# A change to a kernel

A Trainium2 kernel in raw Bass. Each change is traced through the code before it is run; then its result is given, and at the end why.

## The inputs

From the reference program:

~~~python
D_MODEL = 1024
BATCH = 1
SEQ = 256
DEPTH = 1
SSD_INNER = 2 * D_MODEL
SSD_HEAD_DIM = 64
SSD_HEADS = SSD_INNER // SSD_HEAD_DIM
SSD_GROUPS = 8
SSD_HEADS_PER_GROUP = SSD_HEADS // SSD_GROUPS
SSD_STATE = 128
SSD_CONV = 4
SSD_CHUNK = 128
SSD_CONV_DIM = SSD_INNER + 2 * SSD_GROUPS * SSD_STATE
SC_WIDTH = D_MODEL
SC_KERNEL = 3
N_EXPERTS = 64
TOP_K = 8
N_EXPERT_GROUPS = 8
TOPK_EXPERT_GROUPS = 4
D_EXPERT = 256
ROUTED_SCALE = 2.5
MOE_BLOCK = 128
LN_EPS = 1e-5
RMS_EPS = 1e-5
ALPHA = (2.0 * DEPTH) ** 0.25
BETA = (8.0 * DEPTH) ** -0.25
_IN_SIZES = (SSD_INNER, SSD_CONV_DIM, SSD_HEADS, SC_WIDTH, SC_WIDTH, SC_WIDTH, D_MODEL, D_MODEL)
IN_COLS = int(sum(_IN_SIZES))
IN_SPLITS = [int(v) for v in np.cumsum(_IN_SIZES)[:-1]]
DEPTH_2 = 2
HEAD_DIM = 64
FOX_HEADS = 8
FOX_WIDTH = FOX_HEADS * HEAD_DIM
POOL_GROUPS = 4
POOL_WINDOWS = (2, 4, 8, 16)
POOL_WIDTH = D_MODEL - FOX_WIDTH
POOL_GROUP_DIM = POOL_WIDTH // POOL_GROUPS
Q_BLOCK = 128
DECAY_LORA = 64
def setup_inputs(seed=0):
    out = dict(first_inputs(seed))
    for name, value in second_inputs(seed + 1).items():
        if name != "x":
            out[name + "_2"] = value
    return out
def setup_inputs(seed=0):
    import zlib
    import numpy as np
    out = dict(_drawn_inputs(seed))
    spreads = {}
    factors = {'ssd_conv_b': 8.0,
     'ssd_D': 7.569,
     'ssd_norm_w': 2.861,
     'hy_q_gain_2': 4.024,
     'hy_k_gain_2': 4.089,
     'rw_k_k_2': 6.462,
     'rw_ln_b_2': 6.932}
    for name, (base, spread) in spreads.items():
        noise = np.random.default_rng([zlib.crc32(name.encode()), seed]).standard_normal(out[name].shape)
        drawn = base * np.exp(spread * noise) if base else spread * noise
        out[name] = __import__('jax').numpy.asarray(drawn.astype(out[name].dtype))
    for name, factor in factors.items():
        out[name] = (out[name] * factor).astype(out[name].dtype)
    return out
~~~

## The kernel

This version passes the check below. Parts that the changes do not touch are left out, as marked.

~~~python
from contextlib import ExitStack
import concourse.bass as bass
from concourse import mybir
F32 = mybir.dt.float32
F32R = mybir.dt.float32r
I32 = mybir.dt.int32
ALU = mybir.AluOpType
ACT = mybir.ActivationFunctionType
AX_X = mybir.AxisListType.X
P = 128
T = 256
NT = T // P
D = 1024
KC = D // P
INNER = 2 * D
HEADS = 32
GROUPS = 8
HPG = HEADS // GROUPS
HD = 64
# ... lines 20 to 30 left out
CH = 64
# ... lines 32 to 35 left out
EXP_M_HALF = 0.6065306597126334
SLOTS = 6
TW = 2048
BANKS = 8
R_BUFS = (3, 14)
TILE_STAGES = [("ada1", 8), ("z", 8), ("xbc", 16), ("sc", 12), ("gates", 8), ("sc_out", 4), ("gate1a", 2), ("gate1b", 2),
               ("ssd_out", 8),
               ("w_o", 4), ("ada2", 8), ("gate2", 4), ("moe", 3), ("hy_in", 10), ("hy_out", 4),
               ("ffn0", 3 * (D_FF // F_E)), ("rw_r", 4), ("rw_k", 4), ("rw_v", 4), ("rw_o", 4),
               ("ffn1", 3 * (D_FF // F_E))]
UNIT_STAGES = [("ada1", 8), ("h1T", 4), ("z", 8), ("dt", 3), ("xbc", 32), ("sc", 24), ("gates", 16), ("xsT", 8),
# ... lines 47 to 54 stand in the diff
    for name, n in stages:
        out[name] = at
        at += n
    out["end"] = at
    return out
def gate_up_tile(e, half):
    return (3 * e - 1 if e else 0) + half
def down_tile(e, last=False):
    return 3 * e + (2 if last else 4)
TILES = starts(TILE_STAGES)
UNITS = starts(UNIT_STAGES)
N_TILES = TILES["end"]
EXPERTS_BEFORE = {"moe": 0, "ffn0": 1, "ffn1": 1 + D_FF // F_E}
EXPERTS_OF = {"moe": 1, "ffn0": D_FF // F_E, "ffn1": D_FF // F_E}
SPLIT = ("z", "xbc", "sc", "gates", "ssd_out", "sc_out", "w_o", "moe", "hy_in", "hy_out", "ffn0", "rw_r", "rw_k", "rw_v", "rw_o", "ffn1")
ADA_ROWS = {"ada1": 0, "gate1a": 8, "gate1b": 10, "ada2": 12, "gate2": 20}
NEXT = {"ffn0": "rw_r"}
# ... lines 72 to 108 left out
def mu(kind, i, n=0):
# ... lines 110 to 165 left out
def rk(kind, q, i=0):
# ... lines 167 to 176 left out
def build(nc, a, out, dbg=None):
    with ExitStack() as ctx:
# ... lines 179 to 182 left out
        arena = ctx.enter_context(nc.sbuf_tensor("arena", [P, 16 * TW], F32))
# ... lines 184 to 187 left out
        small = ctx.enter_context(nc.sbuf_tensor("small", [P, 520], F32))
# ... lines 189 to 192 left out
        spare = ctx.enter_context(nc.sbuf_tensor("spare", [P, 2, TW], F32))
# ... lines 194 to 196 left out
        def sem(name):
            if name not in sems:
                sems[name] = ctx.enter_context(nc.semaphore(name))
            return sems[name]
        def buf(i, n=1):
            return arena[:, i * TW:(i + n) * TW]
        def rbuf(i, n=1):
            return arena_r[:, (i - R_BUFS[0]) * TW:(i - R_BUFS[0] + n) * TW]
        def tok(ap):
            return ap.rearrange("p (t n) -> p t n", t=NT)
        def feat(ap):
            return ap.rearrange("p (c t) -> p c t", t=T)
        def const(name, n=P):
            return cst[:, CONST[name]:CONST[name] + n]
        def heads(ap, w=HD):
            return ap.rearrange("p (h d) -> p h d", d=w)
        def spread(ap, n):
            return ap.unsqueeze(2).to_broadcast([ap.shape[0], ap.shape[1], n])
        def rows(ap, n):
            return ap.unsqueeze(1).to_broadcast([ap.shape[0], n, ap.shape[1]])
        small_at = starts([("c", 8), ("st", 24), ("mv", 4), ("ms", 2), ("sq", 32), ("rs", 32), ("dt", 64), ("dA", 64),
                           ("dec", 64), ("G", 2 * (EXPERTS + 1)), ("p2", 84), ("one", 1), ("warm", 1)])
        def sml(name, n, off=0):
            at = small_at[name] + off
            return small[:, at:at + n]
# ... lines 222 to 232 left out
        def pb(stage, i):
            return ps[:, bank(stage, i), :]
        def claim(pe, stage, i):
            if use(stage, i):
                pe.wait_ge(sem(f"ps_read{bank(stage, i)}"), use(stage, i))
        def filled(mm, stage, i):
            mm.then_inc(sem(f"ps_full{bank(stage, i)}"), 1)
        def full(eng, stage, i):
            eng.wait_ge(sem(f"ps_full{bank(stage, i)}"), use(stage, i) + 1)
        def read(ins, stage, i):
            ins.then_inc(sem(f"ps_read{bank(stage, i)}"), 1)
        def was_read(eng, stage, i):
            eng.wait_ge(sem(f"ps_read{bank(stage, i)}"), use(stage, i) + 1)
        def modulated(eng, stage, half):
            was_read(eng, stage, 4 * half + 3)
        def all_read(eng, stage, n):
            for i in range(max(0, n - BANKS), n):
                was_read(eng, stage, i)
        def units_in_bank(n, b):
            return (n - b + BANKS - 1) // BANKS
        def slot(stage, i):
            return (TILES[stage] + i) % SLOTS
        def loaded(pe, stage, i, rounds=0):
            pe.wait_ge(sem(f"w_loaded{slot(stage, i)}"), ((TILES[stage] + i) // SLOTS + 1 + rounds) * 16)
        def used(mm, stage, i):
            mm.then_inc(sem(f"w_used{slot(stage, i)}"), 1)
        def splits(stage, i, rounds=0):
# ... lines 260 to 274 left out
            def read(self, ins, stage, i):
                ins.then_inc(sem(f"ps_read{bank(stage, i)}"), 1)
                self.eng.wait_ge(sem(f"ps_read{bank(stage, i)}"), use(stage, i) + 1)
        for s in range(SLOTS):
            sem(f"w_loaded{s}")
            sem(f"w_used{s}")
# ... lines 281 to 285 left out
        hT = feat(buf(4))
# ... lines 287 to 289 left out
        stacked = buf(1)[:, D + 512:D + 512 + T]
# ... lines 291 to 296 left out
        b14, b15 = buf(14), buf(15)
# ... lines 298 to 318 left out
        rt_scores, biased, picked, gsel, part_no, unit = (pairs_of(b14[:, 128 * i:128 * (i + 1)]) for i in range(6))
# ... lines 320 to 367 left out
        hidT_hi, hidT_lo = (rbuf(5)[:, o:o + 512].rearrange("p (t n) -> p t n", t=NT) for o in (1024, 1536))
        hT_hi, hT_lo = feat(rbuf(4)), feat(rbuf(13))
        y_hi, y_lo = feat(rbuf(9, 2)), feat(rbuf(7, 2))
        scv_hi, scv_lo = feat(rbuf(5)), feat(rbuf(11))
        h1_lo = feat(rbuf(3))
        w_hi = [rbuf(i) for i in (9, 10, 11, 12, 7, 8)]
        high3 = [high[:, 0, :], high[:, 1, :], twin_r[:, :]]
        def hi_of(stage, i):
            return w_hi[slot(stage, i)] if stage in ("ffn0", "ffn1") else high3[(TILES[stage] + i) % 3]
        q_tok, k_tok = tok(buf(5)[:, 0:D]), tok(buf(5)[:, D:2 * D])
        v_tok, og = tok(buf(6)[:, 0:D]), tok(buf(6)[:, D:2 * D])
        u_tok = tok(buf(7)[:, 0:D])
        fgate = buf(8, 2)[:, 0:3 * D].rearrange("p (h n) -> p h n", n=3 * P)
        att_tok = tok(buf(9)[:, D:2 * D])
        qT, kTm = feat(buf(10)[:, 0:D]), feat(buf(10)[:, D:2 * D])
        att_l = buf(7)[:, D:2 * D].rearrange("p (s t n) -> p s t n", s=2, t=NT)
        att_p, att_pT = (buf(11)[:, 768 * i:768 * (i + 1)].rearrange("p (s n) -> p s n", s=2) for i in range(2))
        pooledT, catT = feat(buf(12)[:, 0:D]), feat(buf(13))
# ... lines 386 to 406 stand in the diff
        chunk_s = [ap.rearrange("p (h n) -> p h n", n=HD)
                   for ap in (buf(1)[:, D:D + 512], buf(1)[:, D + 512:2 * D], buf(8)[:, 0:512])]
        v_mean = sml("dt", 32)
        def by64(c):
            return slice(CH * c, CH * c + CH)
        def quad(q):
            return q // 2, range(4 * (q % 2), 4 * (q % 2) + 4), slice(512 * (q % 2), 512 * (q % 2) + 512)
        def p2(name, n, off=0):
            return sml("p2", n, P2[name] + off)
# ... lines 416 to 420 left out
        def _(sp):
            def tile(n):
                if n >= SLOTS:
                    sp.wait_ge(sem(f"w_used{n % SLOTS}"), n // SLOTS)
                sp.dma_start(ring[:, n % SLOTS, :], a["weights"][n]).then_inc(sem(f"w_loaded{n % SLOTS}"), 16)
# ... lines 426 to 442 left out
            if dbg:
                for i, (name, ap) in enumerate(dbg):
                    src = {"arena": arena[:], "small": small[:]}[name]
                    sp.dma_start(ap, src).then_inc(sem("dbg"), 16)
                    sp.wait_ge(sem("dbg"), 16 * (i + 1))
        @block.gpsimd
        def _(pool):
            def row(dst, src):
                return pool.dma_start(dst, src.to_broadcast([P, src.shape[1]]))
# ... lines 452 to 457 left out
            pool.dma_start(b15[:, 616:1128], a["router_w"]).then_inc(sem("params1_in"), 16)
            row(rows1, a["rows1"]).then_inc(sem("params1_in"), 16)
            pool.dma_start(sml("p2", 84), a["p2_params"]).then_inc(sem("params1_in"), 16)
# ... lines 461 to 506 left out
            row(buf(7), a["ln1"]).then_inc(sem("ln_in"), 16)
# ... lines 508 to 522 left out
            for s in (3, 4, 5):
                pool.wait_ge(sem(f"w_used{s}"), (TILES["hy_in"] - 1 - s) // SLOTS + 1)
# ... lines 525 to 557 left out
            row(buf(0), a["ln2"]).then_inc(sem("ln_in"), 16)
            pool.wait_ge(sem("combined"), STEPS)
            pool.dma_start(b15[:, 768:1024], a["f_w"]).then_inc(sem("hy_params_in"), 16)
            row(b15[:, 64:200], a["rows2"]).then_inc(sem("hy_params_in"), 16)
            pool.dma_start(b15[:, 256:768], a["pool_w"]).then_inc(sem("hy_params_in"), 16)
            pool.dma_start(b14, a["bands"]).then_inc(sem("hy_params_in"), 16)
            all_read(pool, "hy_out", 4)
            pool.dma_start(buf(0, 2)[:, 0:KC * 288], a["lora1"]).then_inc(sem("lora_in"), 16)
            pool.dma_start(buf(1)[:, 512:512 + D], a["lora2"]).then_inc(sem("lora_in"), 16)
# ... lines 567 to 577 stand in the diff
            clear(0)
            clear(1)
            full(pool, "rk", rk("n", 3, 0))
            full(pool, "rk", rk("n", 3, 1))
            row(buf(12), a["rw_ln"]).then_inc(sem("rw_ln_in"), 16)
            clear(2)
            clear(3)
            pool.wait_ge(sem("rw_ln_in"), 16)
            pool.wait_ge(sem("bonus"), 1)
            all_read(pool, "g2", 4)
            pool_step(pool.tensor_tensor(heads(buf(11)), heads(buf(10)), spread(sml("dec", 32), HD), ALU.mult))
            pool_step(pool.tensor_tensor(heads(buf(11)), heads(buf(11)), spread(v_mean, HD), ALU.add))
            pool_step(pool.tensor_tensor(tok(buf(11)), tok(buf(11)), rows(buf(12)[:, D:2 * D], NT), ALU.add))
            pool_step(pool.tensor_tensor(tok(buf(11)), tok(buf(11)), g_tok, ALU.mult))
            pool_step(pool.tensor_tensor(g_tok, g_tok, rows(buf(12)[:, 0:D], NT), ALU.mult), "y_parts")
# ... lines 593 to 595 left out
        def _(pe):
            late = []
            def carry(mm):
                if late:
                    mm.then_inc(sem(late.pop(0)), 1)
                return mm
            def used_late(stage, i):
                late.append(f"w_used{slot(stage, i)}")
            def split(stage, i, rounds=0):
                pe.wait_ge(sem(f"w_split{slot(stage, i)}"), splits(stage, i, rounds))
# ... lines 606 to 611 left out
            def product_tok(stage, lhs, unit, tile, ready=None):
                for t in range(NT):
                    claim(pe, stage, unit + t)
                for half in range(2):
                    if ready:
                        ready(half)
                    split(stage, tile + half)
                    for t in range(NT):
                        for k in range(4 * half, 4 * half + 4):
                            head, mm = three(pb(stage, unit + t), [part[:, k, tokens(t)] for part in lhs], stage,
                                             tile + half, slice((k % 4) * 512, (k % 4 + 1) * 512),
                                             k == 0, k == KC - 1)
                            if k == 4 * half and t == 0:
                                carry(head)
                        if half:
                            filled(mm, stage, unit + t)
                    if not half:
                        used(mm, stage, tile)
                used_late(stage, tile + 1)
# ... lines 631 to 650 left out
            def small_product(stage, unit, dst, pairs):
                claim(pe, stage, unit)
                for n, (lhs, rhs) in enumerate(pairs):
                    mm = pe.matmul(dst, lhs, rhs, start=(n == 0), stop=(n == len(pairs) - 1))
                    if n == 0 and len(pairs) > 1:
                        carry(mm)
                filled(mm, stage, unit)
# ... lines 658 to 695 left out
            def tokens(t):
                return slice(t * P, (t + 1) * P)
            def experts(stage):
# ... lines 699 to 741 left out
                def step(e, j, rounds=0, first=False, second=False):
                    warm = not first or before > 0
                    gate_up(e, j, rounds, 0, warm)
                    if not first:
                        turn_hidden(e - 1, 1, warm)
                        down(e - 1, down_tile(j - 1), rounds, 0, second, False)
                    gate_up(e, j, rounds, 1, warm)
                    turn_hidden(e, 0, warm)
                    if not first:
                        down(e - 1, down_tile(j - 1), rounds, 1, second, False)
# ... lines 752 to 775 left out
            def count_tokens():
# ... lines 777 to 784 left out
                for t in range(NT):
                    mm = pe.matmul(count_col, picked[:, t, :], ones[:, 0:1], start=(t == 0), stop=(t == NT - 1),
                                   skip_group_check=True)
                mm.then_inc(sem("slots"), 1)
            def rank_experts(k):
                if k == 2:
                    pe.wait_ge(sem("marks"), 2)
                    pe.matmul(rank_sums, ones[0:EXPERTS, :], ranked, start=True, stop=True,
                              skip_group_check=True).then_inc(sem("slots"), 1)
                if k == 4:
                    pe.wait_ge(sem("marks"), 3)
                    pe.matmul(upto_col, le[0:EXPERTS, 0:EXPERTS], extra, start=True, stop=True,
                              skip_group_check=True).then_inc(sem("slots"), 1)
                if k == 7:
# ... lines 799 to 801 left out
                    pe.matmul(owner_sums, ones[0:EXPERTS, :], owned, start=True, stop=True,
                              skip_group_check=True).then_inc(sem("slots"), 1)
            def routed():
# ... lines 805 to 861 left out
                def slot_table(dst, mark):
                    for q in range(16):
                        mm = pe.matmul(dst, token_mark[:, q, :], mark[:, q, :], start=(q == 0), stop=(q == 15),
                                       skip_group_check=True)
# ... lines 866 to 886 left out
            def partial(stage, u):
                claim(pe, stage, 2 * u)
                dst = pb(stage, 2 * u)
                for k in range(KC):
# ... lines 891 to 898 left out
                    if k == 3:
                        used(mm, stage, 2 * u)
                        for half in range(2):
                            r = ADA_ROWS[stage] + 2 * u + half
                            pe.matmul(dst[32 * half:32 * half + 32, 256 * half:256 * half + 256],
                                      ident[0:24, r:r + 1].to_broadcast([24, 32]), ada_bias, start=False, stop=False,
                                      skip_group_check=True)
# ... lines 906 to 924 left out
            def four_chunks(stage):
                def ready(half):
                    was_read(pe, stage, 2 * half)
                    was_read(pe, stage, 2 * half + 1)
# ... lines 929 to 956 left out
            for q in range(16):
# ... lines 958 to 967 left out
                filled(pe.matmul(pb("ssd", 4 * q + 2)[:, 0:256], ident, y_part[:, q % 2, :], start=False, stop=True,
                                 skip_group_check=True), "ssd", 4 * q + 2)
# ... lines 970 to 991 left out
            for j in range(8):
                split("ssd_out", j)
                feat_sum("ssd_out", j, j, (y_hi, y_lo), lambda k: slice(k * P, (k + 1) * P),
                         ready=None if j else lambda k: was_read(pe, "yT", k // 2))
# ... lines 996 to 1027 left out
            for i in range(4):
                src = (q_tok, k_tok)[i // 2]
# ... lines 1030 to 1067 left out
            all_read(pe, "pool", 4)
            for g in range(4):
                small_product("mix", g, pb("mix", g)[:, 0:T], [(pool_w[:, g, :], pooledT[:, g, :])])
# ... lines 1071 to 1073 left out
            all_read(pe, "attT", 2)
            for u in range(2):
                product_tok("hy_out", (hT_hi, hT_lo), 2 * u, 2 * u)
            pe.wait_ge(sem("scaled"), 7)
            turn_tile("f0T", 0)
            pe.wait_ge(sem("f0_ready"), 1)
            turn_tile("f0T", 1)
            all_read(pe, "f0T", 4)
            experts("ffn0")
            pe.wait_ge(sem("acc_read"), 4)
            pe.wait_ge(sem("scaled"), 8)
# ... lines 1085 to 1117 stand in the diff
                small_product("L", i, pb("L", i), [(const("cum"), logw[:, t, cols])])
            claim(pe, "PC", 0)
            for p in range(8):
                for t in range(NT):
# ... lines 1122 to 1127 stand in the diff
            pe.wait_ge(sem("rw_tilde"), 3)
# ... lines 1129 to 1134 stand in the diff
            tiles_of = ((0, 0), (1, 1), (0, 1), (1, 0))
            def unit(kind, q, i=0):
                claim(pe, "rk", rk(kind, q, i))
                return pb("rk", rk(kind, q, i))
            def products(q):
                t, pairs, _ = quad(q)
                for ii in range(2):
                    dst = [unit("ab", q, 2 * ii + j) for j in range(2)]
                    for i in range(2):
                        for n, side in enumerate((kTf, bTf)):
                            p, cols = pairs[2 * ii + i], slice((2 * i + n) * P, (2 * i + n + 1) * P)
                            for j, c in tiles_of:
# ... lines 1147 to 1149 left out
                                if i == n == 1 and j != c:
                                    filled(mm, "rk", rk("ab", q, 2 * ii + j))
# ... lines 1152 to 1225 left out
            def chain(c):
                t, at = c // 2, by64(c % 2)
                dst = unit("s", c)
                for h in range(RW_H):
                    p, j, cols = h // 2, h % 2, slice(h * HD, (h + 1) * HD)
                    out = dst[by64(j), p * HD:(p + 1) * HD]
                    pe.matmul(out, b_hat[at, t, cols], u_rw[at, t, cols], start=(p == 0), stop=False,
                              skip_group_check=True)
                    mm = pe.matmul(out, k_hat[at, t, cols], v_rw[at, t, cols], start=False, stop=(c == 0),
                                   skip_group_check=True)
# ... lines 1236 to 1307 left out
        def _(act):
# ... lines 1309 to 1312 left out
            def copy_units(stage, n, dst, func=ACT.Copy):
                for i in range(n):
                    full(act, stage, i)
                    step.read(fn(dst(i), pb(stage, i), func), stage, i)
# ... lines 1317 to 1323 left out
            def round_tile(stage, i, rounds=0, turn=False):
                loaded(act, stage, i, rounds)
                s = slot(stage, i)
                if turn or (stage not in ("ffn0", "ffn1", "moe") and i >= 3):
                    act.wait_ge(sem(f"w_used{slot(stage, i - 3)}"), (TILES[stage] + i - 3) // SLOTS + 1)
                fn(hi_of(stage, i), ring[:, s, :], ACT.Copy).then_inc(sem(f"w_hi{s}"), 1)
            def round_ahead(stage, u, n):
                for i in ((0, 1, 2) if u < 0 else (2 * u + 3, 2 * u + 4)):
                    if i < n:
                        round_tile(stage, i)
# ... lines 1334 to 1336 left out
            def hT_parts(stage, gain=None):
                for i in range(4):
                    full(act, stage, i)
                    if gain is None:
                        fn(rbuf(4)[:, i * 512:(i + 1) * 512], pb(stage, i), ACT.Copy).then_inc(sem("hT_hi"), 1)
# ... lines 1342 to 1348 left out
            def root(n, off=0):
                roots[0] += 1
                act.wait_ge(sem("root_asked"), roots[0])
                step(fn(sml("rs", n, off), sml("sq", n, off), ACT.Sqrt), "root_done")
            scales = [0]
            def centred_rows(t):
                scales[0] += 1
                act.wait_ge(sem("scale_ready"), scales[0])
                fn(x[:, t, :], x[:, t, :], ACT.Identity, bias=sml("ms", 1, t),
                   scale=sml("rs", 1, t)).then_inc(sem("scaled"), 1)
# ... lines 1359 to 1366 left out
            def warm(func):
                step(fn(sml("warm", 1), sml("one", 1), func))
            def experts(stage):
# ... lines 1370 to 1373 left out
                def hidden(e, t, warm=True):
# ... lines 1375 to 1377 left out
                    fn(hidT_hi[:, t, :], ps[:, 6 + t, 0:T], ACT.Copy).then_inc(sem(f"hidT_hi{t}"), 1)
# ... lines 1379 to 1405 left out
            def routed():
# ... lines 1407 to 1412 left out
                def y_rounded(i):
                    if i >= 2:
                        act.wait_ge(sem("combined"), i - 1)
                    for n in range(2):
                        full(act, "moe", mu("y", i, n))
                        fn(y_high[:, i % 2, n * 512:(n + 1) * 512], pb("moe", mu("y", i, n)),
                           ACT.Copy).then_inc(sem("y_high"), 1)
# ... lines 1420 to 1508 left out
            for q in range(16):
# ... lines 1510 to 1518 left out
                if q == 13:
                    was_read(act, "ssd", 4 * (GROUPS - 1) + 2)
                    fn(rbuf(5), buf(11), ACT.Copy).then_inc(sem("scv_hi"), 1)
# ... lines 1522 to 1539 left out
            for j in range(8):
                act.wait_ge(sem("merged"), j + 1)
                fn(hT_hi[:, j, :], ga[:, j, :], ACT.Copy).then_inc(sem("hi_w_o"), 1)
# ... lines 1543 to 1586 left out
            for i in range(10):
# ... lines 1588 to 1597 left out
                if i == 8:
                    act.wait_ge(sem(f"w_used{slot('hy_in', 7)}"), (TILES["hy_in"] + 7) // SLOTS + 1)
                    round_tile("hy_out", 0)
                    act.wait_ge(sem(f"w_used{slot('hy_in', 8)}"), (TILES["hy_in"] + 8) // SLOTS + 1)
# ... lines 1602 to 1630 left out
            fn(rbuf(4)[:, D:2 * D], buf(13)[:, D:2 * D], ACT.Copy).then_inc(sem("hi_catT"), 1)
            for i in range(2):
                full(act, "attT", i)
                fn(rbuf(4)[:, i * 512:(i + 1) * 512], pb("attT", i), ACT.Copy).then_inc(sem("hi_catT"), 1)
            round_tiles("hy_out", 2, 3)
            round_tiles("ffn0", 0, 1)
            root(1, 0)
            scaled_rows()
            root(1, 1)
            hT_parts("f0T", p2("ffn_norm", 8))
            experts("ffn0")
            root(1, 0)
            scaled_rows()
            root(1, 1)
            round_tile("rw_r", 2)
            scaled_feat("r0T", hT, p2("mix_norm", 8, 8))
            def round_variant(n):
# ... lines 1648 to 1693 stand in the diff
                full(act, "artT", i)
# ... lines 1695 to 1700 stand in the diff
                t, _, cols = quad(q)
                for dst, kind in ((u_rw, "z"), (yv, "y0")):
                    full(act, "rk", rk(kind, q))
                    copy_unit(dst[:, t, cols], kind, q)
            def level(q, lv):
                if lv < 5:
                    full(act, "rk", rk(f"x{lv}", q, 1 if 1 <= lv <= 3 else 0))
                    copy_unit(nq[:, q, :, :].rearrange("p h n -> p (h n)"), f"n{lv}", q)
                if lv == 0:
                    read(fn(mq[q][:, :, 1, :], heads(pb("rk", rk("x0", q))), ACT.Copy), "rk", rk("x0", q))
            def solved(q):
                t, _, cols = quad(q)
                for dst, kind in ((a_til, "at"), (u_rw, "u")):
# ... lines 1714 to 1752 left out
        def _(dve):
            step = Steps(dve, "dve_order")
            ts, tt, stt = dve.tensor_scalar, dve.tensor_tensor, dve.scalar_tensor_tensor
            M, A, S = ALU.mult, ALU.add, ALU.subtract
            roots = [0]
            def inverse_root(n, off=0):
                roots[0] += 1
                dve.wait_ge(sem("root_done"), roots[0])
                step(dve.reciprocal(sml("rs", n, off), sml("rs", n, off)))
# ... lines 1762 to 1825 left out
            def rest_of_tile(stage, i, rounds=0):
                s = slot(stage, i)
                dve.wait_ge(sem(f"w_hi{s}"), splits(stage, i, rounds))
                tt(ring_lo[:, s, :], ring[:, s, :], hi_of(stage, i).bitcast(F32), S).then_inc(sem(f"w_split{s}"), 1)
            def rest_ahead(stage, u, n):
                for i in ((0, 1, 2) if u < 0 else (2 * u + 3, 2 * u + 4)):
                    if i < n:
                        rest_of_tile(stage, i)
# ... lines 1834 to 1911 left out
            def experts(stage):
# ... lines 1913 to 1917 left out
                def hidden(e, t):
                    dve.wait_ge(sem(f"hidT_hi{t}"), before + e + 1)
                    tt(hidT_lo[:, t, :], ps[:, 6 + t, 0:T], hidT_hi[:, t, :].bitcast(F32), S).then_inc(sem(f"hidT{t}"), 1)
# ... lines 1921 to 1949 left out
            step(dve.tensor_copy(c_cols, spread(sml("sq", 8), 32)), "c_cols")
# ... lines 1951 to 2214 left out
            step(dve.tensor_reduce(sml("sq", 32), heads(buf(12)), AX_X, A))
# ... lines 2216 to 2224 left out
            def row_max(h):
# ... lines 2226 to 2228 left out
                src = pb("att", 3 * h)[:, 0:3 * P].rearrange("p (b n) -> p b n", n=P)
# ... lines 2230 to 2256 left out
            rest_of_tiles("ffn0", 0, 1)
# ... lines 2258 to 2268 left out
            def ffn(stage):
                experts(stage)
                for i in range(4):
                    cols, t = slice(i % 2 * 512, i % 2 * 512 + 512), i // 2
# ... lines 2273 to 2279 left out
                        if i == 1:
                            ask_rms(0)
            ffn("ffn0")
            rms_of_second("r0_ready")
            rest_of_tile("rw_r", 2)
            def shift(half):
                c = slice(4 * half, 4 * half + 4)
# ... lines 2287 to 2357 stand in the diff
            step(tt(v_mean, v_mean, sml("dec", 32), M), "bonus")
            eye = const("eye", CH)
            def tile_heads(ap, t):
                return heads(tok(ap)[:, t, :])
            def tile_squares(t):
                step(tt(tile_heads(b15, t), tile_heads(b14, t), tile_heads(b14, t), M))
            def tile_spread(t):
                step(dve.tensor_reduce(sml("sq", 16, 16 * t), tile_heads(b15, t), AX_X, A))
                step(ts(sml("sq", 16, 16 * t), sml("sq", 16, 16 * t), 1.0 / HD, GN_EPS, M, A), "root_asked")
            def tile_out(t, first, count, name=None):
                at = slice(first * HD, (first + count) * HD)
                y = yv[:, t, at]
                step(tt(heads(y), heads(y), spread(sml("rs", count, 16 * t + first), HD), M))
                step(tt(y, y, g_tok[:, t, at], M))
                step(tt(y, y, tok(buf(11))[:, t, at], A), name)
# ... lines 2373 to 2382 left out
            def level(q, lv):
                if lv == 0:
                    full(dve, "rk", rk("x0", q))
                    tt(mq[q][:, :, 2, :], mq[q][:, :, 2, :], rows(eye, 8), A).then_inc(sem("rk_x"), 1)
# ... lines 2387 to 2473 left out
def _consts(np):
# ... lines 2475 to 2485 left out
    row, col = j % CH, np.arange(CH)[None, :]
# ... lines 2487 to 2502 left out
    at = [0]
# ... lines 2504 to 2615 left out
~~~

## The check

Each version is built for the chip and then run in the instruction-level simulator with its race detector on. The run must end, and the outputs must be finite and agree with the reference within bounds. A version can fail by a data race, a semaphore race, a deadlock, NaN or inf, wrong values, a read of memory that it has not written, or a refusal by the build. The simulator fills memory that was never written with NaN and refuses most reads of bytes that still belong to an earlier tile. The race detector takes semaphore waits and drains, with what follows from them, as order. Queue order serves between TensorE's matmuls and transposes, except in the row-tile case below; on another engine it does not order a compute instruction's write after an earlier compute instruction's read, whatever the distance. It also counts as data races, when nothing orders them, two engines on one PSUM bank and 32-partition quadrant, reads included; two matmuls from different row tiles of one tiling mode into one bank and quadrant; and two Pool instructions in which different Q7 cores both read or both write the same 16 partitions, the cores being counted from each operand's start partition. A wait on an engine's compute instruction covers its earlier compute instructions. Most reads of SBUF or PSUM bytes last written under another tensor's name are refused, padding included.

## Change 1, to the kernel above

~~~diff
--- before.py
+++ after.py
@@ -47,8 +47,8 @@
                ("BT", 2), ("dec", 2), ("ssd", 64), ("gate1a", 2), ("sc_out", 8), ("gate1b", 2), ("yT", 8), ("ssd_out", 8), ("w_o", 4),
                ("ada2", 8), ("gate2", 4), ("h2T", 4), ("router", 3), ("moe", 0), ("a0T", 4), ("f", 3), ("hy_in", 10), ("qkT", 4),
                ("att", 24), ("pool", 4), ("mix", 4), ("attT", 2), ("hy_out", 4), ("f0T", 4), ("r0T", 4),
-               ("rw_r", 4), ("rw_k", 4), ("rw_v", 4), ("lw", 1), ("la", 1), ("lg", 2), ("w2", 4), ("a2", 4),
-               ("g2", 4), ("L", 4), ("PC", 1), ("artT", 8), ("bT", 4), ("kT", 4), ("rk", 117),
+               ("lwa", 1), ("lg", 3), ("rw_r", 4), ("w2", 4), ("rw_k", 4), ("L", 4), ("PC", 1), ("a2", 4), ("rw_v", 4),
+               ("artT", 8), ("bT", 4), ("kT", 4), ("g2", 4), ("rk", 117),
                ("yoT", 4), ("rw_o", 4), ("f1T", 4)]
 def starts(stages):
     at, out = 0, {}
@@ -386,21 +386,24 @@
         bands = b14.rearrange("p (j g t) -> p j g t", j=NT, g=4)
         pool_w = b15[:, 256:768].rearrange("p (g n) -> p g n", g=4)
         rows2 = b15[:, 64:200]
-        variant = [feat(buf(6)), feat(buf(7))]
-        variant_hi, variant_lo = [feat(rbuf(11)), feat(rbuf(12))], [feat(rbuf(6)), feat(rbuf(7))]
+        variant_at = (6, 13)
+        variant = [feat(buf(i)) for i in variant_at]
+        variant_hi, variant_lo = [feat(rbuf(11)), feat(rbuf(12))], [feat(rbuf(i)) for i in variant_at]
         shifted = feat(buf(5))
         lora1 = buf(0, 2)[:, 0:KC * 288].rearrange("p (k n) -> p k n", n=288)
+        mixed_wag = buf(7).rearrange("p (k n) -> p k n", n=256)
+        mixed_g2 = buf(1)[:, 256:512].rearrange("p (k n) -> p k n", n=32)
         lora2 = buf(1)[:, 512:512 + D]
         lora_wa, lora_g, lora_g2 = b14[:, 0:256], b14[:, 256:512], b14[0:32, 512:768]
         g2a, g2b = b14[:, D:2 * D], b15[0:32, D:2 * D]
-        logw, a_tok, g_tok, r_til, v_rw = tok(buf(11)), tok(buf(12)), tok(spare[:, 0, :]), tok(buf(8)), tok(buf(10))
+        logw, a_tok, g_tok, r_til, v_rw = tok(buf(0)), tok(buf(12)), tok(spare[:, 0, :]), tok(buf(8)), tok(buf(10))
         kk, rkk = tok(buf(13)), tok(spare[:, 1, :])
-        a_til, b_hat, k_hat = tok(buf(6)), tok(buf(3)), tok(buf(9))
+        a_til, b_hat, k_hat = tok(buf(7)), tok(buf(3)), tok(buf(9))
         r_tok = r_til
         p_cum, p_inv = tok(buf(4)), tok(buf(5))
         art = buf(4, 2).rearrange("p (c r t) -> p c r t", r=2, t=T)
         bTf, kTf = feat(buf(11)), feat(buf(12))
-        u_rw, yv = tok(buf(7)), tok(b14)
+        u_rw, yv = tok(buf(6)), tok(b14)
         mq = [b.rearrange("p (h s n) -> p h s n", h=8, s=4) for b in (b15, twin[:, 0:TW], spare[:, 1, :], buf(13))]
         nq = buf(0).rearrange("p (q h n) -> p q h n", q=4, h=8)
         chunk_g = buf(1)[:, 0:D].rearrange("p (c h n) -> p c h n", c=2, n=CH)
@@ -567,11 +570,18 @@
             pool.dma_start(b14[:, D:2 * D], a["g2"][0:P, :]).then_inc(sem("lora_in"), 16)
             pool.dma_start(b15[0:32, D:2 * D], a["g2"][P:160, :]).then_inc(sem("lora_in"), 16)
             row(b15[:, 0:D], a["rw_kk_ka"][:, 0:D]).then_inc(sem("kk_in"), 16)
+            pool.wait_ge(sem("lora_in"), 64)
+            pool.wait_ge(sem(f"w_used{slot('ffn0', 29)}"), (TILES["ffn0"] + 29) // SLOTS + 1)
+            for dst, src, m in ((mixed_wag[:, :, 0:64], lora1[:, :, 0:64], 1), (mixed_wag[:, :, 64:128], lora1[:, :, 64:128], 4),
+                                (mixed_wag[:, :, 128:256], lora1[:, :, 128:256], 5), (mixed_g2, lora1[:, :, 256:288], 5)):
+                pool.tensor_tensor(dst, src, spread(p2("mu", KC, m * KC), src.shape[2]),
+                                   ALU.mult).then_inc(sem("mixed"), 1)
             full(pool, "r0T", 3)
             row(buf(3), a["rw_w0a0"]).then_inc(sem("w0a0_in"), 16)
-            full(pool, "lg", 1)
-            row(buf(6)[:, 0:D], a["rw_kk_ka"][:, D:2 * D]).then_inc(sem("ka_rk_in"), 16)
-            row(buf(7)[:, 0:D], a["rw_rk"]).then_inc(sem("ka_rk_in"), 16)
+            full(pool, "rw_r", 0)
+            row(buf(10)[:, 0:D], a["rw_kk_ka"][:, D:2 * D]).then_inc(sem("ka_in"), 16)
+            pool.wait_ge(sem("rw_tilde"), 3)
+            row(buf(13)[:, 0:D], a["rw_rk"]).then_inc(sem("rk_in"), 16)
             def clear(q):
                 full(pool, "rk", rk("z", q))
                 pool.memset(mq[q][:, :, 0, :], 0.0).then_inc(sem("rk_zero"), 1)
@@ -1085,33 +1095,46 @@
             turn_tile("r0T", 0)
             pe.wait_ge(sem("r0_ready"), 1)
             turn_tile("r0T", 1)
-            for n, stage in enumerate(("rw_r", "rw_k", "rw_v")):
-                for u in range(2):
-                    product_tok(stage, (variant_hi[n % 2], variant_lo[n % 2]), 2 * u, 2 * u,
-                                ready=lambda half: pe.wait_ge(sem("variant_lo"), 2 * n + half + 1))
+            def stream(stage, n, u):
+                product_tok(stage, (variant_hi[n % 2], variant_lo[n % 2]), 2 * u, 2 * u,
+                            ready=lambda half: pe.wait_ge(sem("variant_lo"), 2 * n + half + 1))
             pe.wait_ge(sem("lora_in"), 64)
-            pe.wait_ge(sem("variant"), 8)
-            small_product("lw", 0, pb("lw", 0)[0:64, 0:T], [(lora1[:, k, 0:64], variant[1][:, k, :]) for k in range(KC)])
-            pe.wait_ge(sem("variant"), 10)
-            small_product("la", 0, pb("la", 0)[64:128, 0:T], [(lora1[:, k, 64:128], variant[0][:, k, :]) for k in range(KC)])
-            pe.wait_ge(sem("variant"), 12)
-            small_product("lg", 0, pb("lg", 0)[:, 0:T], [(lora1[:, k, 128:256], variant[1][:, k, :]) for k in range(KC)])
-            small_product("lg", 1, pb("lg", 1)[0:32, 0:T], [(lora1[:, k, 256:288], variant[1][:, k, :]) for k in range(KC)])
-            pe.wait_ge(sem("lora_in"), 64)
-            was_read(pe, "lw", 0)
-            was_read(pe, "la", 0)
-            all_read(pe, "lg", 2)
+            def lora_sums(unit, w, moving, last, ready):
+                if not last:
+                    claim(pe, *unit)
+                m = w.shape[2]
+                for k in range(KC):
+                    ready(k)
+                    g = slice(32 * (k % 4), 32 * (k % 4) + 32) if m == 32 else slice(0, P)
+                    open_, close = (3, 4) if m == 32 else (0, KC - 1)
+                    mm = pe.matmul(pb(*unit)[g, 0:T], w[:, k, :], moving[:, k, :], start=not last and k <= open_,
+                                   stop=last and k >= close, skip_group_check=True)
+                    if k == 0:
+                        carry(mm)
+                if last:
+                    filled(mm, *unit)
+            def turned_part(k):
+                if k % 2 == 0:
+                    was_read(pe, "r0T", k // 2)
+            def shifted_part(k):
+                if k % 4 == 0:
+                    pe.wait_ge(sem("shifted"), k // 4 + 1)
+            lora_sums(("lwa", 0), lora1[:, :, 0:128], hT, False, turned_part)
+            lora_sums(("lg", 0), lora1[:, :, 128:256], hT, False, turned_part)
+            lora_sums(("lg", 1), lora1[:, :, 256:288], hT, False, turned_part)
+            pe.wait_ge(sem("mixed"), 4)
+            lora_sums(("lwa", 0), mixed_wag[:, :, 0:128], shifted, True, shifted_part)
+            lora_sums(("lg", 0), mixed_wag[:, :, 128:256], shifted, True, shifted_part)
+            lora_sums(("lg", 1), mixed_g2, shifted, True, shifted_part)
+            stream("rw_r", 0, 0)
+            was_read(pe, "lg", 1)
+            small_product("lg", 2, pb("lg", 2)[0:32, 0:T], [(const("sum4", HEADS), stacked)])
+            was_read(pe, "lwa", 0)
             for i in range(4):
                 cols, t = slice(i // 2 * 512, i // 2 * 512 + 512), i % 2
                 small_product("w2", i, pb("w2", i), [(lora_wa[0:64, tokens(t)], lora2[0:64, cols])])
-            for i in range(4):
-                cols, t = slice(i // 2 * 512, i // 2 * 512 + 512), i % 2
-                small_product("a2", i, pb("a2", i), [(lora_wa[64:128, tokens(t)], lora2[64:128, cols])])
-            pe.wait_ge(sem("lora_in"), 64)
-            for i in range(4):
-                cols, t = slice(i // 2 * 512, i // 2 * 512 + 512), i % 2
-                small_product("g2", i, pb("g2", i), [(lora_g[:, tokens(t)], g2a[:, cols]),
-                                                     (lora_g2[:, tokens(t)], g2b[:, cols])])
+            stream("rw_r", 0, 1)
+            stream("rw_k", 1, 0)
             pe.wait_ge(sem("logw"), 1)
             for i in range(4):
                 cols, t = slice(i // 2 * 512, i // 2 * 512 + 512), i % 2
@@ -1122,6 +1145,12 @@
                     mm = pe.matmul(pb("PC", 0)[:, p * 4 + 2 * t:p * 4 + 2 * t + 2], logw[:, t, p * P:(p + 1) * P],
                                    const("ind", 2), start=True, stop=True)
             filled(mm, "PC", 0)
+            stream("rw_k", 1, 1)
+            for i in range(4):
+                cols, t = slice(i // 2 * 512, i // 2 * 512 + 512), i % 2
+                small_product("a2", i, pb("a2", i), [(lora_wa[64:128, tokens(t)], lora2[64:128, cols])])
+            for u in range(2):
+                stream("rw_v", 2, u)
             pe.wait_ge(sem("rw_tilde"), 2)
             for p in range(8):
                 turn("artT", p, [src[:, t, p * P:(p + 1) * P] for src in (a_til, r_til) for t in range(NT)])
@@ -1129,6 +1158,11 @@
             turn_all("bT", b_hat, KC)
             pe.wait_ge(sem("rw_tilde"), 4)
             turn_all("kT", k_hat, KC)
+            all_read(pe, "lg", 3)
+            for i in range(4):
+                cols, t = slice(i // 2 * 512, i // 2 * 512 + 512), i % 2
+                small_product("g2", i, pb("g2", i), [(lora_g[:, tokens(t)], g2a[:, cols]),
+                                                     (lora_g2[:, tokens(t)], g2b[:, cols])])
             all_read(pe, "artT", 8)
             all_read(pe, "bT", 4)
             all_read(pe, "kT", 4)
@@ -1648,46 +1682,57 @@
                 for half in range(2):
                     act.wait_ge(sem("variant"), 2 * n + half + 1)
                     at = slice(half * D, (half + 1) * D)
-                    fn(rbuf(11 + n % 2)[:, at], buf(6 + n % 2)[:, at], ACT.Copy).then_inc(sem("variant_hi"), 1)
+                    fn(rbuf(11 + n % 2)[:, at], buf(variant_at[n % 2])[:, at], ACT.Copy).then_inc(sem("variant_hi"), 1)
+            def out_rows(stage, dst, i):
+                full(act, stage, i)
+                step.read(fn(dst[:, i % 2, i // 2 * 512:(i // 2 + 1) * 512], pb(stage, i), ACT.Copy), stage, i)
+            warm(ACT.Tanh)
             round_variant(0)
-            for n, (stage, dst) in enumerate((("rw_r", r_tok), ("rw_k", k_hat), ("rw_v", v_rw))):
-                for i in range(4):
-                    if i == 0 and n == 0:
-                        round_variant(1)
-                    if i % 2 == 0:
-                        round_ahead("rw_r", 2 * n + i // 2, 12)
-                    full(act, stage, i)
-                    if i == 3 and n == 0:
-                        round_variant(2)
-                    step.read(fn(dst[:, i % 2, i // 2 * 512:(i // 2 + 1) * 512], pb(stage, i), ACT.Copy), stage, i)
-                    if i == 1 and n == 2:
-                        root(32)
-            warm(ACT.Tanh)
-            full(act, "lw", 0)
-            step.read(fn(lora_wa[0:64, :], pb("lw", 0)[0:64, 0:T], ACT.Tanh), "lw", 0)
-            full(act, "la", 0)
-            step.read(fn(lora_wa[64:128, :], pb("la", 0)[64:128, 0:T], ACT.Copy), "la", 0)
+            full(act, "lwa", 0)
+            step(fn(lora_wa[0:64, :], pb("lwa", 0)[0:64, 0:T], ACT.Tanh))
+            step.read(fn(lora_wa[64:128, :], pb("lwa", 0)[64:128, 0:T], ACT.Copy), "lwa", 0)
+            round_variant(1)
+            full(act, "lg", 1)
+            step.read(fn(stacked, pb("lg", 1)[:, 0:T], ACT.Copy), "lg", 1)
+            round_ahead("rw_r", 0, 12)
             warm(ACT.Sigmoid)
             full(act, "lg", 0)
             step.read(fn(lora_g, pb("lg", 0)[:, 0:T], ACT.Sigmoid), "lg", 0)
-            full(act, "lg", 1)
-            step.read(fn(lora_g2, pb("lg", 1)[0:32, 0:T], ACT.Sigmoid), "lg", 1)
+            for i in range(2):
+                out_rows("rw_r", r_tok, i)
+            full(act, "lg", 2)
+            step.read(fn(lora_g2, pb("lg", 2)[0:32, 0:T], ACT.Sigmoid), "lg", 2)
+            round_ahead("rw_r", 1, 12)
             all_read(act, "w2", 4)
-            step(fn(buf(11), buf(11), ACT.Sigmoid), "w_sigmoid")
-            all_read(act, "a2", 4)
-            step(fn(buf(12), buf(12), ACT.Sigmoid), "a_sigmoid")
-            copy_units("g2", 4, lambda i: g_tok[:, i % 2, i // 2 * 512:(i // 2 + 1) * 512])
+            step(fn(buf(0), buf(0), ACT.Sigmoid), "w_sigmoid")
+            for i in range(2, 4):
+                out_rows("rw_r", r_tok, i)
+            round_variant(2)
+            round_ahead("rw_r", 2, 12)
+            for i in range(2):
+                out_rows("rw_k", k_hat, i)
+            round_ahead("rw_r", 3, 12)
             warm(ACT.Exp)
             for i in range(4):
                 cols, t = slice(i // 2 * 512, i // 2 * 512 + 512), i % 2
                 full(act, "L", i)
-                act.wait_ge(sem("kk_done"), 1)
                 act.wait_ge(sem("l_before"), i + 1)
                 step(fn(p_cum[:, t, cols], pb("L", i), ACT.Exp))
                 step.read(fn(p_inv[:, t, cols], pb("L", i), ACT.Exp, scale=-1.0), "L", i)
-            step(fn(buf(6), buf(6), ACT.Exp), "p_before")
+            step(fn(buf(7), buf(7), ACT.Exp), "p_before")
             full(act, "PC", 0)
             step.read(fn(sml("G", 32), pb("PC", 0)[:, 0:32], ACT.Exp), "PC", 0)
+            for i in range(2, 4):
+                out_rows("rw_k", k_hat, i)
+            round_ahead("rw_r", 4, 12)
+            root(32)
+            warm(ACT.Sigmoid)
+            all_read(act, "a2", 4)
+            step(fn(buf(12), buf(12), ACT.Sigmoid), "a_sigmoid")
+            act.wait_ge(sem("ka_used"), 1)
+            for i in range(4):
+                out_rows("rw_v", v_rw, i)
+            act.wait_ge(sem("kk_done"), 1)
             for i in range(8):
                 if i == 4:
                     act.wait_ge(sem("rw_tilde"), 4)
@@ -1695,6 +1740,7 @@
                 step.read(fn(buf(4, 2)[:, i * 512:(i + 1) * 512], pb("artT", i), ACT.Copy), "artT", i)
             copy_units("bT", 4, lambda i: buf(11)[:, i * 512:(i + 1) * 512])
             copy_units("kT", 4, lambda i: buf(12)[:, i * 512:(i + 1) * 512])
+            copy_units("g2", 4, lambda i: g_tok[:, i % 2, i // 2 * 512:(i // 2 + 1) * 512])
             def copy_unit(dst, kind, q, i=0):
                 read(fn(dst, pb("rk", rk(kind, q, i)), ACT.Copy), "rk", rk(kind, q, i))
             def value_sums(q):
@@ -2287,71 +2333,80 @@
                 was_read(dve, "r0T", 2 * half)
                 was_read(dve, "r0T", 2 * half + 1)
                 step(tt(shifted[:, c, 1:T], hT[:, c, 0:T - 1], hT[:, c, 1:T], S))
-                step(ts(shifted[:, c, 0:1], hT[:, c, 0:1], -1.0, None, M))
+                step(ts(shifted[:, c, 0:1], hT[:, c, 0:1], -1.0, None, M), "shifted")
             def rest_of_variant(n, half):
                 dve.wait_ge(sem("variant_hi"), 2 * n + half + 1)
-                at = slice(half * D, (half + 1) * D)
-                step(tt(rbuf(6 + n % 2)[:, at], buf(6 + n % 2)[:, at], rbuf(11 + n % 2)[:, at].bitcast(F32), S),
-                     "variant_lo")
-            shift(0)
-            before_use = {2: ("rw_r", 3), 3: ("rw_k", 3), 4: ("rw_v", 3), 5: ("lw", 0)}
-            for n, m in enumerate((0, 2, 3, 1, 4, 5)):
-                if n in before_use:
-                    full(dve, *before_use[n])
-                for c in range(KC):
-                    step(stt(out=variant[n % 2][:, c, :], in0=shifted[:, c, :], scalar=p2("mu", 1, m * KC + c),
+                at, i = slice(half * D, (half + 1) * D), variant_at[n % 2]
+                step(tt(rbuf(i)[:, at], buf(i)[:, at], rbuf(11 + n % 2)[:, at].bitcast(F32), S), "variant_lo")
+            def half_variant(n, half):
+                for c in range(4 * half, 4 * half + 4):
+                    step(stt(out=variant[n % 2][:, c, :], in0=shifted[:, c, :], scalar=p2("mu", 1, (0, 2, 3)[n] * KC + c),
                              in1=hT[:, c, :], op0=M, op1=A), "variant" if c % 4 == 3 else None)
-                    if n == 0 and c == 3:
-                        shift(1)
-                        rest_of_variant(0, 0)
-                if n < 3:
-                    for half in range(1 if n == 0 else 0, 2):
-                        rest_of_variant(n, half)
-                if 1 <= n < 4:
-                    rest_ahead("rw_r", 2 * n - 2, 12)
-                    if n < 3:
-                        rest_ahead("rw_r", 2 * n - 1, 12)
-                if n == 3:
-                    dve.wait_ge(sem("kk_in"), 16)
-                    all_read(dve, "rw_k", 4)
-                    step(tt(kk, k_hat, rows(b15[:, 0:D], NT), M))
-                    step(tt(buf(12), buf(13), buf(13), M))
-                    step(dve.tensor_reduce(sml("sq", 32), heads(buf(12)), AX_X, A))
-                    step(ts(sml("sq", 32), sml("sq", 32), 1e-24, None, ALU.max), "root_asked")
-                    inverse_root(32)
-                    step(tt(heads(buf(13)), heads(buf(13)), spread(sml("rs", 32), HD), M))
-            dve.wait_ge(sem("w0a0_in"), 16)
-            for stage, dst, off in (("w2", logw, 0), ("a2", a_tok, D)):
+            def add_rows(stage, dst, row_at):
                 for i in range(4):
                     cols, t = slice(i // 2 * 512, i // 2 * 512 + 512), i % 2
                     full(dve, stage, i)
-                    step.read(tt(dst[:, t, cols], pb(stage, i), buf(3)[:, off + i // 2 * 512:off + i // 2 * 512 + 512], A),
+                    step.read(tt(dst[:, t, cols], pb(stage, i), buf(3)[:, row_at + i // 2 * 512:row_at + i // 2 * 512 + 512], A),
                               stage, i)
+            shift(0)
+            shift(1)
+            half_variant(0, 0)
+            half_variant(0, 1)
+            rest_of_variant(0, 0)
+            rest_of_variant(0, 1)
+            half_variant(1, 0)
+            half_variant(1, 1)
+            for half in range(2):
+                rest_of_variant(1, half)
+            rest_ahead("rw_r", 0, 12)
+            full(dve, "lwa", 0)
+            full(dve, "lg", 0)
+            full(dve, "lg", 1)
+            dve.wait_ge(sem("w0a0_in"), 16)
+            add_rows("w2", logw, 0)
+            rest_ahead("rw_r", 1, 12)
             dve.wait_ge(sem("w_sigmoid"), 1)
-            step(ts(buf(11), buf(11), -EXP_M_HALF, None, M), "logw")
-            tmp = tok(buf(4))
-            dve.wait_ge(sem("ka_rk_in"), 32)
-            all_read(dve, "rw_r", 4)
-            step(tt(rkk, r_tok, rows(buf(7)[:, 0:D], NT), M))
-            dve.wait_ge(sem("a_sigmoid"), 1)
-            dve.wait_ge(sem("ka_rk_in"), 32)
-            step(stt(out=tmp, in0=a_tok, scalar=-1.0, in1=rows(buf(6)[:, 0:D], NT), op0=A, op1=M))
-            step(stt(out=buf(9), in0=buf(4), scalar=1.0, in1=buf(9), op0=A, op1=M), "kk_done")
-            step(tt(buf(3), buf(13), buf(12), M))
-            step(tt(rkk, rkk, k_hat, M))
+            step(ts(buf(0), buf(0), -EXP_M_HALF, None, M), "logw")
+            full(dve, "rw_r", 3)
+            half_variant(2, 0)
+            half_variant(2, 1)
+            for half in range(2):
+                rest_of_variant(2, half)
+            rest_ahead("rw_r", 2, 12)
+            rest_ahead("rw_r", 3, 12)
             for i in range(4):
                 cols, t = slice(i // 2 * 512, i // 2 * 512 + 512), i % 2
                 full(dve, "L", i)
                 step(tt(a_til[:, t, cols], pb("L", i), logw[:, t, cols], S), "l_before")
+            dve.wait_ge(sem("kk_in"), 16)
+            all_read(dve, "rw_k", 4)
+            step(tt(kk, k_hat, rows(b15[:, 0:D], NT), M))
+            step(tt(buf(12), buf(13), buf(13), M))
+            step(dve.tensor_reduce(sml("sq", 32), heads(buf(12)), AX_X, A))
+            step(ts(sml("sq", 32), sml("sq", 32), 1e-24, None, ALU.max), "root_asked")
+            add_rows("a2", a_tok, D)
+            rest_ahead("rw_r", 4, 12)
+            inverse_root(32)
+            step(tt(heads(buf(13)), heads(buf(13)), spread(sml("rs", 32), HD), M))
+            all_read(dve, "rw_r", 4)
             all_read(dve, "L", 4)
-            rw_mask = const("rw", 2 * CH)
             step(tt(buf(8), buf(8), buf(4), M), "rw_tilde")
             dve.wait_ge(sem("p_before"), 1)
-            step(stt(out=buf(6), in0=buf(13), scalar=-1.0, in1=buf(6), op0=M, op1=M), "rw_tilde")
+            step(stt(out=buf(7), in0=buf(13), scalar=-1.0, in1=buf(7), op0=M, op1=M), "rw_tilde")
+            tmp = tok(buf(4))
+            dve.wait_ge(sem("ka_in"), 16)
+            dve.wait_ge(sem("a_sigmoid"), 1)
+            step(stt(out=tmp, in0=a_tok, scalar=-1.0, in1=rows(buf(10)[:, 0:D], NT), op0=A, op1=M), "ka_used")
+            step(stt(out=buf(9), in0=buf(4), scalar=1.0, in1=buf(9), op0=A, op1=M), "kk_done")
+            step(tt(buf(3), buf(13), buf(12), M))
             step(tt(buf(3), buf(3), buf(5), M), "rw_tilde")
             step(tt(buf(9), buf(9), buf(5), M), "rw_tilde")
+            rw_mask = const("rw", 2 * CH)
+            all_read(dve, "rw_v", 4)
+            dve.wait_ge(sem("rk_in"), 16)
+            step(tt(rkk, r_til, k_hat, M))
+            step(tt(rkk, rkk, rows(buf(13)[:, 0:D], NT), M))
             step(dve.tensor_reduce(sml("dec", 32), heads(spare[:, 1, :]), AX_X, A))
-            all_read(dve, "rw_v", 4)
             step(dve.tensor_reduce(v_mean, heads(buf(10)), AX_X, A))
             step(ts(v_mean, v_mean, 1.0 / HD, None, M))
             step(tt(heads(buf(10)), heads(buf(10)), spread(v_mean, HD), S), "v_centred")
~~~

### Trace

1. Hunks in order.
 - Unit table: `lw`, `la`, `lg` 2 become `lwa` 1, `lg` 3; `w2`, `L`, `PC`, `a2`, `g2` move between the `rw_*` products.
 - Views: `variant_at = (6, 13)`, `mixed_wag` in buf 7, `mixed_g2` in buf 1 columns 256:512, `logw` to buf 0, `a_til` to buf 7, `u_rw` to buf 6.
 - Pool: four products with semaphore `mixed`; `ka_rk_in` splits into `ka_in` (buf 10) and `rk_in` (buf 13).
 - PE: `stream` and `lora_sums`; w2, L, PC, a2 are interleaved with the streams, g2 goes after kT.
 - ACT: new order of roundings, reads and warms; new semaphore `ka_used`.
 - DVE: new order; `rkk` is formed from `r_til` and the scaled `k_hat`.

2. Unit table. Old sum up to kT plus g2: 12+1+1+2+4+4+4+4+1+8+4+4 = 49. New: 1+3+4+4+4+4+1+4+4+8+4+4+4 = 49, so `rk` starts where it did. Offsets from `lwa`: lwa 0, lg 1-3, rw_r 4-7, w2 8-11, rw_k 12-15, L 16-19, PC 20, a2 21-24, rw_v 25-28. `units_in_bank` counts units modulo `BANKS` = 8 (the body of `bank` is left out, but that function and `all_read` fix the modulus). Each bank's units are issued by PE in rising order, for example offsets 1, 9, 17, 25. So each `claim` waits for the preceding unit in its bank: w2 0 for lwa 0, w2 1 for lg 0, w2 2 for lg 1, w2 3 for lg 2.

3. Views. Do `mixed_g2`, `lora1`, `lora2` and `stacked` overlap? `lora1` takes 8*288 = 2304 columns, so it ends at buf 1 column 256; `mixed_g2` is 256:512, `lora2` 512:1536, `stacked` 1536:1792. Disjoint. `logw` covers `lora1`, but its first write follows `full(dve, "w2", 0)`, and PE issues w2 after all the `lora_sums`, having waited `mixed` 4. Those reads are ordered ahead of it.

4. Pool products. Can buf 7 still be in use as a rounded ffn0 tile? The stages before `ffn0` sum to 101, so tile 29 is number 130, slot 130 % 6 = 4, and `w_hi[4]` is `rbuf(7)`. The wait is on that slot with 130 // 6 + 1 = 22. Whether a later ffn0 tile uses slot 4 depends on `D_FF`, which is left out. The factors are m = 1, 4, 5 on columns 0:64, 64:128, 128:288, the same as the removed variants for lw, la and lg. The operands are in SBUF and start at partition 0, so each Q7 core keeps its own partitions.

5. `lora_sums`. For `lg` 1, m = 32 and the output rows are 32*(k%4), with `start` for k = 0..3, one per quadrant. By the Trainium skill's PSUM page `first_mm` clears bits per bank and quadrant, so four starts in one bank do not disturb each other. The second pass has no start and adds on. lwa, lg 0 and lg 1 lie in three banks, so leaving their groups open together is sound. The sum h·w + shifted·(mu w) equals the old variant product.

6. `late` and `carry`. `product_tok` gives tile 2u its `used` on a matmul, but tile 2u+1 goes through `used_late`, which only appends a name. The increment is attached by the next `carry(mm)`. At entry the six `lora_sums` calls each call `carry` once. During `stream("rw_r", 0, 0)` `carry` is called at both heads, then `used_late("rw_r", 1)` leaves at least the tile 1 name in `late`.
 Which instruction pops it? Next come `small_product("lg", 2, ...)` with one pair and four `small_product("w2", ...)` with one pair each. The guard is `if n == 0 and len(pairs) > 1: carry(mm)`, so none of them pops. The first possible pop is the half 0 head of `stream("rw_r", 0, 1)`, after w2.

7. ACT's matching order: `lwa` reads, `round_variant(1)`, the `lg` 1 read into `stacked`, then `round_ahead("rw_r", 0, 12)`, then `warm(ACT.Sigmoid)`, `full(act, "lg", 0)` and the `lg` 0 read.
 `round_ahead` with u = 0 takes i = 3 and 4. In `round_tile`, `i >= 3` for `rw_r` gives `act.wait_ge(sem(f"w_used{slot(stage, i - 3)}"), (TILES[stage] + i - 3) // SLOTS + 1)`.
 For i = 3 that is tile 0, whose `used` sits on the last half 0 matmul of the first stream: satisfied. For i = 4 it is tile 1, whose increment is still in `late`.

8. Can PE reach the second stream while ACT stands at tile 4? PE passes `was_read(pe, "lg", 1)`, since ACT read `lg` 1 before `round_ahead`. `lg` 2 at offset 3 claims the bank of the last r0T unit (offset -5+... corrected: offset 3-8 = -5, the unit before r0T's four, an f0T unit), read long before. `was_read(pe, "lwa", 0)` passes, and w2 0 (offset 8) claims lwa's bank, which was read.
 w2 1 (offset 9) then runs `claim(pe, "w2", 1)`, waiting `ps_read` of the bank of `lg` 0. The only read of `lg` 0 that increments it is `step.read(fn(lora_g, pb("lg", 0)[:, 0:T], ACT.Sigmoid), "lg", 0)`, which ACT issues after `round_ahead`.

9. The cycle: ACT waits for `w_used` of tile 1; that increment rides on the head of `stream("rw_r", 0, 1)`; PE is held ahead of it at w2 1's claim; that claim needs ACT's `lg` 0 read, behind ACT's wait. Could another increment meet the `w_used` count? The slot gets one per tile; the earlier tile in the slot brings it to n // 6 and the next one, n + 6, is loaded only after this use. No. Could DVE free either? DVE only does `full` on `lg` 0 and never reads it. Could an older backlog in `late` help? It would only delay tile 1 further. In the code before, PE went straight from the first stream to the second with no ACT read between, so the same wait was met.

10. Remaining places. `rkk` = r·exp(L)·k·exp(-L) cancels to r·k. Buf 13's `rw_rk` row follows `rw_tilde` 3, after the last `buf(13)` read as kk. Buf 10's row follows `full(pool, "rw_r", 0)`, after ffn0's use of `rbuf(10)`, and `ka_used` guards ACT's `v_rw` write. g2 reads b14 and b15 on PE before any `rk` unit fills, so mq[0] and yv come later. No fault is seen there.

11. Weighing: the cycle between ACT and PE is certain on every schedule, as both queues issue in order and no third party holds either count. Hidden DVE scratch in buf 7 leaves a possible race, but only a possible one. The forecast is that the run stops with ACT on `w_used` of `rw_r` tile 1 and PE on the bank of `lg` 0.

Verdict before the run: it deadlocks (chance of passing: 6 in 100).

### Result

The version deadlocked.

~~~text
DeadlockException: Deadlock detected!
simulate(): machine quiescent with 21 timeline(s) still parked — deadlock:
  Core 0: ACT waits for PE, PE waits for ACT.
  The program has branches, so an instruction said to be still to come may never run.
  Core 0: ACT is stuck at I-13546 (Activation, kernel.py:1363): w_used3 (Sem113) is 22 and must be >= 23. PE I-9079 (Matmult, kernel.py:619) would add 1, but comes 5 instructions after I-9070, where PE is stuck; 4 more instructions would add to it.
  Core 0: PE is stuck at I-9070 (Matmult, kernel.py:664): ps_read2 (Sem139) is 36 and must be >= 37. ACT I-13550 (Activation, kernel.py:1700) would add 1, but comes 4 instructions after I-13546, where ACT is stuck; 22 more instr
~~~

## Trying a fix

Step 9 found it: ACT needs w_used3 at 23 (tile 1); its increment follows PE's claim of bank 2, where ps_read2 is 36 of 37. Tiles 8 and 10 repeat it through PC, a2 and rw_v claims; for tile 10 DVE's l_before joins. The message is cut.

~~~diff
--- before.py
+++ after.py
@@ -1695,5 +1695,4 @@
             full(act, "lg", 1)
             step.read(fn(stacked, pb("lg", 1)[:, 0:T], ACT.Copy), "lg", 1)
-            round_ahead("rw_r", 0, 12)
             warm(ACT.Sigmoid)
             full(act, "lg", 0)
@@ -1703,4 +1702,5 @@
             full(act, "lg", 2)
             step.read(fn(lora_g2, pb("lg", 2)[0:32, 0:T], ACT.Sigmoid), "lg", 2)
+            round_ahead("rw_r", 0, 12)
             round_ahead("rw_r", 1, 12)
             all_read(act, "w2", 4)
@@ -1709,8 +1709,7 @@
                 out_rows("rw_r", r_tok, i)
             round_variant(2)
-            round_ahead("rw_r", 2, 12)
             for i in range(2):
                 out_rows("rw_k", k_hat, i)
-            round_ahead("rw_r", 3, 12)
+            round_ahead("rw_r", 2, 12)
             warm(ACT.Exp)
             for i in range(4):
@@ -1725,4 +1724,5 @@
             for i in range(2, 4):
                 out_rows("rw_k", k_hat, i)
+            round_ahead("rw_r", 3, 12)
             round_ahead("rw_r", 4, 12)
             root(32)
@@ -2374,5 +2374,4 @@
                 rest_of_variant(2, half)
             rest_ahead("rw_r", 2, 12)
-            rest_ahead("rw_r", 3, 12)
             for i in range(4):
                 cols, t = slice(i // 2 * 512, i // 2 * 512 + 512), i % 2
@@ -2386,4 +2385,5 @@
             step(ts(sml("sq", 32), sml("sq", 32), 1e-24, None, ALU.max), "root_asked")
             add_rows("a2", a_tok, D)
+            rest_ahead("rw_r", 3, 12)
             rest_ahead("rw_r", 4, 12)
             inverse_root(32)
~~~

Each rounding now follows the ACT reads that PE needs before it can carry the awaited tile's increment, and DVE gives l_before ahead of tiles 9 and 10. Tile order and semaphore counts stay the same. A data race or overlap in left-out code, hidden until now by the deadlock, is the main risk; a further wait cycle seems less likely. Chance of passing: 66 in 100.

The patched version passed the check.

The run confirms that the patch cures the wait cycle; no chip ran it. Only roundings, with their waits, and DVE's rests moved in their queues; no wait was added. It gives up some rounding ahead: tile 4 now waits behind the `lg` 2 read. The hunks for tiles 8 and 10 were not tested alone. PE is another place: there a deferred `w_used` would have to be attached before any claim that needs an ACT read queued behind the wait for it.

## Why change 1 failed

An increment must stand in its engine's queue ahead of any wait there that depends on it, directly or through another engine. That follows from code and message. Before the change PE ran the streams back to back, so the next stream's head carried each deferred name that ACT's `round_ahead` waited for, with no ACT read queued behind that wait needed between. A chip would hang too: the Trainium skill's hang page names unsatisfiable semaphore waits as a cause.

The trace in hindsight. The forecast was right. Steps 6 to 9 decided it, and I-13550 is the `lg` 0 read they name. Recounted: 49 units either way; offsets lg 0 = 1, w2 1 = 9. Step 1's line on the unit table is wrong about `g2`: it goes after `kT`, not between the `rw_*` products. The message fixes tile 1 at 22*6+3 = 135, so `rw_r` starts at 134 and ffn0 has 33 tiles. That closes step 4's doubt: tile 130 is the last ffn0 tile in slot 4. Step 8's claim for lg 2 leaned on the left-out body of `bank`. Step 10 saw no further fault, yet by the code the waits for tiles 5 and 7 also close cycles at PC and a2. The possible buf 7 race of step 11 does not show in the run of the patched version.

To carry over. When single-pair products are moved between streams whose last `w_used` increment is deferred to a later `carry`, find the instruction that really carries it. Then check that no wait ahead of it, a bank claim or another, needs, directly or through another engine, work queued behind the wait for that increment.
